# A change to a kernel

A Trainium2 kernel in Tile. Each change is traced through the code before it is run; then its result is given, and at the end why.

## The inputs

From the reference program:

~~~python
D_MODEL = 1024
BATCH = 1
SEQ = 128
DEPTH = 1
DEC_BATCH = 1
DEC_SEQ = 512
PAST_LEN = 128
GRID_W = 64
HEAD_DIM = 64
A_HEADS = 8
A_KV_HEADS = 2
B_HEADS = 8
A_WIDTH = A_HEADS * HEAD_DIM
A_KV_WIDTH = A_KV_HEADS * HEAD_DIM
B_WIDTH = B_HEADS * HEAD_DIM
D_FF = 4 * D_MODEL
WIN_H = 8
WIN_W = 16
Q_BLOCK = 128
ROPE_BASE = 10000.0
ROPE_PAIRS = HEAD_DIM // 4
RMS_EPS = 1e-6
N_MOD = 6
IN_SPLITS = (A_WIDTH, A_KV_WIDTH, A_KV_WIDTH, B_WIDTH, B_WIDTH, B_WIDTH, D_MODEL, D_MODEL)
IN_WIDTH = sum(IN_SPLITS)
SPLIT_POINTS = tuple(int(i) for i in np.cumsum(IN_SPLITS)[:-1])
NEG_INF = -1e30
kernel_name = 'hybrid_dit_gqa_natten_prefix_step'
_drawn_inputs = setup_inputs
def setup_inputs(seed: int = 0) -> dict:
    key = jax.random.key(seed)
    ks = jax.random.split(key, 24)
    nrm = jax.random.normal
    f32 = jnp.float32
    d = D_MODEL
    return {
        'x_prompt': nrm(ks[0], (BATCH, SEQ, d), f32),
        'x_sample': nrm(ks[1], (DEC_BATCH, DEC_SEQ, d), f32),
        'cache_a_k': nrm(ks[2], (DEC_BATCH, DEPTH, PAST_LEN, A_KV_HEADS, HEAD_DIM), f32),
        'cache_a_v': nrm(ks[3], (DEC_BATCH, DEPTH, PAST_LEN, A_KV_HEADS, HEAD_DIM), f32),
        'cache_b_k': nrm(ks[4], (DEC_BATCH, DEPTH, PAST_LEN, B_HEADS, HEAD_DIM), f32),
        'cache_b_v': nrm(ks[5], (DEC_BATCH, DEPTH, PAST_LEN, B_HEADS, HEAD_DIM), f32),
        'c': nrm(ks[6], (DEC_BATCH, d), f32),
        'c_ctx': nrm(ks[7], (d,), f32),
        'w_mod': nrm(ks[8], (DEPTH, d, N_MOD * d), f32) * (0.5 * d ** -0.5),
        'b_mod': nrm(ks[9], (DEPTH, N_MOD * d), f32) * 0.01,
        'norm1_g': 1.0 + 0.01 * nrm(ks[10], (DEPTH, d), f32),
        'norm2_g': 1.0 + 0.01 * nrm(ks[11], (DEPTH, d), f32),
        'w_in': nrm(ks[12], (DEPTH, d, IN_WIDTH), f32) * d ** -0.5,
        'q_norm_g': 1.0 + 0.01 * nrm(ks[13], (DEPTH, HEAD_DIM), f32),
        'k_norm_g': 1.0 + 0.01 * nrm(ks[14], (DEPTH, HEAD_DIM), f32),
        'nat_bias': nrm(ks[15], (DEPTH, B_HEADS, 2 * WIN_H - 1, 2 * WIN_W - 1), f32) * 0.1,
        'w_br_a': nrm(ks[16], (DEPTH, A_WIDTH, d), f32) * A_WIDTH ** -0.5,
        'w_br_b': nrm(ks[17], (DEPTH, B_WIDTH, d), f32) * B_WIDTH ** -0.5,
        'w_out': nrm(ks[18], (DEPTH, d, d), f32) * d ** -0.5,
        'w_mlp_in': nrm(ks[19], (DEPTH, d, D_FF), f32) * d ** -0.5,
        'w_mlp_out': nrm(ks[20], (DEPTH, D_FF, d), f32) * D_FF ** -0.5,
        'final_norm_g': 1.0 + 0.01 * nrm(ks[21], (d,), f32),
    }
def setup_inputs(seed=0):
    import zlib
    import numpy as np
    out = dict(_drawn_inputs(seed))
    spreads = {}
    factors = {'cache_a_k': 8.0,
     'cache_a_v': 8.0,
     'cache_b_k': 5.364,
     'cache_b_v': 4.339,
     'b_mod': 3.775,
     'norm1_g': 6.096,
     'norm2_g': 8.0,
     'q_norm_g': 8.0,
     'k_norm_g': 5.818,
     'nat_bias': 8.0,
     'final_norm_g': 5.519}
    for name, (base, spread) in spreads.items():
        noise = np.random.default_rng([zlib.crc32(name.encode()), seed]).standard_normal(out[name].shape)
        drawn = base * np.exp(spread * noise) if base else spread * noise
        out[name] = __import__('jax').numpy.asarray(drawn.astype(out[name].dtype))
    for name, factor in factors.items():
        out[name] = (out[name] * factor).astype(out[name].dtype)
    return out
~~~

## The kernel

This version passes the check below.

~~~python
import math
from contextlib import ExitStack
import numpy as np
import concourse.bass as bass
import concourse.tile as tile
from concourse import mybir
from concourse._compat import with_exitstack
F32 = mybir.dt.float32
F32R = mybir.dt.float32r
AF = mybir.ActivationFunctionType
OP = mybir.AluOpType
AX = mybir.AxisListType
P = 128
NT = 640
HT = 320
KT = 8
EPS = 1e-6
FIRST = (4, 5, 0)
AFILL = (1, 10, 2, 6, 3, 14)
BFILL = (11, 7, 15, 12, 8, 16, 13, 9, 17)
NR = 9
STEP = 1900
MANUAL = False
NG = 1
NBIAS = 1280
HALVES = (slice(0, HT), slice(HT, NT))
@with_exitstack
def trunk_layer(ctx: ExitStack, tc: tile.TileContext, xT, cT, cRow, wmodA, wmodB, bmod, gains, qkg, tabs, consts,
                cacheK, cacheV, bias, w_in, w_br, w_out, w1, w2, yT, akT, avT, bkT, bvT):
    nc = tc.nc
    PE, ACT, DVE = nc.tensor, nc.scalar, nc.vector
    if MANUAL:
        ctx.enter_context(tc.manual_schedule())
    cst = ctx.enter_context(tc.tile_pool(name="cst", bufs=1))
    sp = ctx.enter_context(tc.tile_pool(name="sp", bufs=1))
    wp = ctx.enter_context(tc.tile_pool(name="wp", bufs=1))
    hp_ = ctx.enter_context(tc.tile_pool(name="hp", bufs=1))
    pp = ctx.enter_context(tc.tile_pool(name="pp", bufs=1, space=bass.MemoryType.PSUM))
    phase = ExitStack()
    ctx.callback(phase.close)
    cur = {}
    def open_phase(name, nu):
        phase.close()
        cur["p"] = phase.enter_context(tc.tile_pool(name=name, bufs=1, reuse_waits="tile"))
        cur["nu"] = nu
        return cur["p"]
    def u(name, dt=F32):
        return cur["p"].tile([P, NT], dt, tag="u", bufs=cur["nu"], name=name)
    def u512(name, dt=F32, bufs=6):
        return cur["p"].tile([P, 512], dt, tag="r", bufs=bufs, name=name)
    def h_pair(name):
        return tuple(hp_.tile([P, NT], F32R, tag="h", bufs=16, name=name + x) for x in "hl")
    def o_tile(name, dt=F32):
        return hp_.tile([P, NT], dt, tag="o", bufs=9, name=name)
    def v_tile(name):
        return cur["p"].tile([P, NT], F32R, tag="v", bufs=26, name=name)
    def small(name, n=2, bufs=24):
        return sp.tile([P, n], F32, tag=f"s{n}", bufs=bufs, name=name)
    def ps_g():
        return pp.tile([P, 512], F32, tag="g", bufs=NG, name="pg")
    def ps_s():
        return pp.tile([P, 2, 512], F32, tag="s", bufs=2, name="pss")
    def ps_t():
        return pp.tile([P, 512], F32, tag="t", bufs=3 - NG, name="pt")
    def ps_o():
        return pp.tile([P, 512], F32, tag="o", bufs=1, name="po")
    def r32(ap):
        return ap.bitcast(F32)
    ACT.preload_act_table_set("natural_log_exp_and_others")
    p0 = open_phase("p0", 13)
    cc = cst.tile([P, KT, 2], F32, name="cc")
    nc.sync.dma_start(cc, cT)
    con = cst.tile([P, 2 * P + 2], F32, name="con")
    nc.sync.dma_start(con, consts)
    ident, blk, sel = con[:, 0:P], con[:, P:2 * P], con[0:4, 2 * P:2 * P + 2]
    gn = cst.tile([P, 3, KT], F32, name="gn")
    nc.sync.dma_start(gn, gains)
    bm = cst.tile([P, 48], F32, name="bm")
    nc.sync.dma_start(bm, bmod)
    qk_g = cst.tile([P, 2], F32, name="qk_g")
    nc.sync.dma_start(qk_g, qkg)
    ones = cst.tile([P, P], F32, name="ones")
    DVE.memset(ones, 1.0 / 1024.0)
    eps = cst.tile([P, 1], F32, name="eps")
    DVE.memset(eps, EPS)
    xs = []
    for f in range(KT):
        x = u(f"x{f}")
        nc.sync.dma_start(x, xT[:, f, :])
        xs.append(x)
    sc_e = cst.tile([P, KT, 2], F32, name="sc_e")
    ACT.activation(sc_e, cc, AF.Exp, scale=-1.0)
    DVE.tensor_scalar(sc_e, sc_e, 1.0, None, op0=OP.add)
    DVE.reciprocal(sc_e, sc_e)
    DVE.tensor_mul(sc_e, sc_e, cc)
    cst4 = cst.tile([P, KT, 4], F32R, name="cst4")
    ACT.activation(cst4[:, :, 0:2], sc_e, AF.Copy)
    DVE.tensor_sub(cst4[:, :, 2:4], sc_e, r32(cst4[:, :, 0:2]))
    b1 = cst.tile([P, 48], F32, name="b1")
    DVE.tensor_scalar(b1, bm, 1.0, None, op0=OP.add)
    def sq_add(acc, x, f, sl):
        if f == 0:
            ACT.activation(acc[:, sl], x[:, sl], AF.Square)
        else:
            q = u("sq")
            ACT.activation(q[:, sl], x[:, sl], AF.Square)
            DVE.tensor_add(acc[:, sl], acc[:, sl], q[:, sl])
    def rstd_half(acc, rstd, h):
        sl = HALVES[h]
        p = ps_t()
        PE.matmul(p[:, :HT], ones, acc[:, sl], start=True, stop=True)
        ACT.activation(rstd[:, sl], p[:, :HT], AF.Ln, bias=eps)
        ACT.activation(rstd[:, sl], rstd[:, sl], AF.Exp, scale=-0.5)
    acc = u("acc")
    rstd = u("rstd")
    for f in range(KT):
        sq_add(acc, xs[f], f, slice(0, NT))
    for h in range(2):
        rstd_half(acc, rstd, h)
    def w_order():
        for n in FIRST + AFILL:
            yield ("in", n), w_in[n]
        for n in BFILL:
            yield ("in", n), w_in[n]
        for n in range(KT):
            for key, src in ((("in", 18 + n), w_in[18 + n]), (("in", 26 + n), w_in[26 + n]), (("br", n), w_br[n])):
                if key[0] == "br" or key[1] not in BFILL:
                    yield key, src
        for n in range(KT):
            yield ("out", n), w_out[n]
        for c in range(4):
            for n in range(KT):
                yield ("w1", 8 * c + n), w1[8 * c + n]
            for n in range(KT):
                yield ("w2", 8 * c + n), w2[c, n]
    class Weights:
        def __init__(self):
            self.order = list(w_order())
            self.pos = {k: i for i, (k, _) in enumerate(self.order)}
            self.st, self.t = {}, {}
            self.nd = self.nc = self.live = 0
        def dma(self):
            if self.nd < len(self.order):
                st = wp.tile([P, KT, P], F32, tag="st", bufs=2, name="wst")
                nc.sync.dma_start(st, self.order[self.nd][1].rearrange("p (k n) -> p k n", k=KT))
                self.st[self.nd] = st
            self.nd += 1
        def conv(self):
            while self.nd <= min(self.nc + 1, len(self.order) - 1):
                self.dma()
            st = self.st.pop(self.nc)
            hi = wp.tile([P, KT, P], F32R, tag="wh", bufs=3, name="wh")
            lo = wp.tile([P, KT, P], F32R, tag="wl", bufs=3, name="wl")
            ACT.activation(hi, st, AF.Copy)
            DVE.tensor_sub(lo, st, r32(hi))
            self.t[self.nc] = (hi, lo)
            self.nc += 1
            self.live += 1
        def get(self, *key):
            i = self.pos[key]
            while self.nc <= i:
                self.conv()
            return self.t.pop(i)
        def done(self):
            self.live -= 1
            self.ahead()
        def ahead(self):
            if self.live < 3 and self.nc < len(self.order):
                self.conv()
    W = Weights()
    def gemm_k(ps, w, x, h, k, xk, first, last):
        wh, wl = w
        xh, xl = x[xk]
        sl = HALVES[h]
        PE.matmul(ps, wh[:, k], xh[:, sl], start=first, stop=False)
        PE.matmul(ps, wh[:, k], xl[:, sl], start=False, stop=False)
        PE.matmul(ps, wl[:, k], xh[:, sl], start=False, stop=last)
    def gemm(ps, w, x, h, ks=range(KT)):
        ks = list(ks)
        for i, k in enumerate(ks):
            gemm_k(ps, w, x, h, k, i if len(ks) < KT else k, i == 0, i == len(ks) - 1)
    def split(dst, src, sl=slice(None)):
        ACT.activation(dst[0][:, sl], src[:, sl], AF.Copy)
        DVE.tensor_sub(dst[1][:, sl], src[:, sl], r32(dst[0][:, sl]))
    SEGS = {0: ((slice(0, P), 0), (slice(P, HT), 1)), 1: ((slice(HT, NT), 1),)}
    def modulate(dst, xn, s, sh, h):
        hf = u("hf")
        for sl, g in SEGS[h]:
            ACT.activation(dst[0][:, sl], xn[:, sl], AF.Identity, scale=s[:, g:g + 1], bias=sh[:, g:g + 1])
            DVE.tensor_scalar(hf[:, sl], xn[:, sl], s[:, g:g + 1], sh[:, g:g + 1], op0=OP.mult, op1=OP.add)
        sl = HALVES[h]
        DVE.tensor_sub(dst[1][:, sl], hf[:, sl], r32(dst[0][:, sl]))
    W0 = [W.get("in", n) for n in FIRST]
    pa, pb = ps_s(), ps_s()
    g0, g1_ = ps_g(), ps_t()
    acc0 = [(pa[:, 0, :HT], pa[:, 1, :HT]), (pb[:, 0, :HT], pb[:, 1, :HT]), (g0[:, :HT], g1_[:, :HT])]
    H1 = []
    for f in range(KT):
        pm = ps_o()
        for q in range(4):
            st = p0.tile([P, 512], F32, tag="ms", bufs=6, name="ms")
            nc.sync.dma_start(st, wmodA[f, :, q * 512:(q + 1) * 512])
            mh = p0.tile([P, 512], F32R, tag="mh", bufs=5, name="mh")
            ml = p0.tile([P, 512], F32R, tag="ml", bufs=5, name="ml")
            ACT.activation(mh, st, AF.Copy)
            DVE.tensor_sub(ml, st, r32(mh))
            for kk in range(2):
                k = 2 * q + kk
                for w in (mh, ml):
                    PE.matmul(pm[0:4, :256], cst4[:, k], w[:, kk * 256:(kk + 1) * 256],
                              start=(k == 0 and w is mh), stop=(k == 7 and w is ml))
        mrow = p0.tile([4, 256], F32, tag="mrow", bufs=2, name="mrow")
        ACT.activation(mrow, pm[0:4, :256], AF.Copy)
        pt = ps_t()
        PE.matmul(pt[:, 0:2], mrow[:, 0:P], sel, start=True, stop=True)
        PE.matmul(pt[:, 2:4], mrow[:, P:2 * P], sel, start=True, stop=True)
        sh, s = small("sh1"), small("sc1")
        DVE.tensor_scalar(sh, pt[:, 0:2], bm[:, f:f + 1], None, op0=OP.add)
        DVE.tensor_scalar(s, pt[:, 2:4], b1[:, 8 + f:9 + f], gn[:, 0, f:f + 1], op0=OP.add, op1=OP.mult)
        xn = u("xn")
        DVE.tensor_mul(xn, xs[f], rstd)
        hp = h_pair(f"h{f}")
        for h in range(2):
            modulate(hp, xn, s, sh, h)
        H1.append(hp)
        for i in range(3):
            for h in range(2):
                gemm_k(acc0[i][h], W0[i], H1, h, f, f, f == 0, f == KT - 1)
    kp = open_phase("attn", 20)
    cos, sin = u512("cos", bufs=NR), u512("sin", bufs=NR)
    nc.sync.dma_start(cos, tabs[0])
    nc.sync.dma_start(sin, tabs[1])
    ck, cv = u("ck"), u("cv")
    nc.sync.dma_start(ck, cacheK)
    nc.sync.dma_start(cv, cacheV)
    SHUF = [(i + 16) % 32 for i in range(32)]
    def r_(name, dt=F32):
        return u512(name, dt, NR)
    def kt_tile(name):
        return kp.tile([P, 896], F32R, tag="k", bufs=8, name=name)
    def qk_norm(raw, g, h):
        sl = HALVES[h]
        sq = r_("qsq")
        ACT.activation(sq[:, :HT], raw[:, sl], AF.Square)
        pt = ps_t()
        PE.matmul(pt[:, :HT], blk, sq[:, :HT], start=True, stop=True)
        rs = r_("qrs")
        ACT.activation(rs[:, :HT], pt[:, :HT], AF.Ln, bias=eps)
        ACT.activation(rs[:, :HT], rs[:, :HT], AF.Exp, scale=-0.5)
        DVE.scalar_tensor_tensor(raw[:, sl], raw[:, sl], g, rs[:, :HT], op0=OP.mult, op1=OP.mult)
    def rope(raw):
        lat = raw[:, P:NT]
        rot, t = r_("rot"), r_("rt")
        DVE.stream_shuffle(rot, lat, SHUF)
        DVE.tensor_mul(rot, rot, sin)
        DVE.tensor_mul(t, lat, cos)
        DVE.tensor_add(lat, t, rot)
    def half(e):
        return slice(64 * e, 64 * e + 64)
    def q_part(qs, e, sl, src):
        ACT.activation(qs[half(e), sl], src[half(e)], AF.Copy, scale=0.125)
        DVE.scalar_tensor_tensor(qs[half(1 - e), sl], src[half(e)], 0.125, r32(qs[half(e), sl]),
                                 op0=OP.mult, op1=OP.subtract)
    def k_part(k, e, dst, src):
        s = src[half(e)]
        ACT.activation(k[0][half(e), dst], s, AF.Copy)
        DVE.tensor_sub(k[1][half(e), dst], s, r32(k[0][half(e), dst]))
    def k_dup(k, e, n):
        for t in k:
            nc.sync.dma_start(r32(t[half(1 - e), :n]), r32(t[half(e), :n]))
    def v_cols(v, t0, n):
        vv = v[:, t0 * 256:(t0 + n) * 256].rearrange("p (a b) -> p a b", b=P)
        return vv[:, :, 0:64], vv[:, :, 64:P]
    def v_stack(raw, cvp):
        v = kp.tile([P, 6 * 256], F32R, tag="V", bufs=2, name="vst")
        for t0, n in ((5, 1), (0, 4), (4, 1)):
            if t0 == 5:
                s = cvp
            else:
                s = ps_t()
                for j in range(n):
                    PE.transpose(s[:, j * P:(j + 1) * P], raw[:, (t0 + j) * P:(t0 + j + 1) * P], ident)
                s = s[:, :n * P]
            s = s.rearrange("p (a d) -> p a d", d=64)
            vh, vl = v_cols(v, t0, n)
            ACT.activation(vh, s, AF.Copy)
            DVE.tensor_sub(vl, s, r32(vh))
        return lambda t, e: v[:, t * 256 + e * P:t * 256 + (e + 1) * P]
    def p_split(pt, n):
        ph, pl = r_("ph", F32R), r_("pl", F32R)
        ACT.activation(ph[:, :n], pt[:, :n], AF.Copy)
        DVE.tensor_sub(pl[:, :n], pt[:, :n], r32(ph[:, :n]))
        return ph, pl
    def combine(dst, ps, n):
        t = r_("ct")
        ACT.activation(t[0:64, :n], ps[64:P], AF.Copy)
        DVE.tensor_add(dst, ps[0:64], t[0:64, :n])
    def normalise(p, sm):
        rc = small("rc", 1)
        DVE.reciprocal(rc, sm)
        DVE.tensor_scalar(p, p, rc, None, op0=OP.mult)
    class HeadA:
        nS, nT = 4, 5
        def __init__(self, hd):
            self.j, self.e, self.g = hd // 2, hd % 2, hd // 4
            self.need = ("aq", self.j)
        def S(self, qt):
            if qt == 0:
                self.p = []
            q = AQ[self.j][self.e][:, P + qt * P:P + (qt + 1) * P]
            kh, kl = AK[self.g]
            ps = ps_s()
            for j in range(2):
                c = slice(P + j * HT, P + (j + 1) * HT)
                PE.matmul(ps[:, j, :HT], q, kh[:, c], start=True, stop=False)
                PE.matmul(ps[:, j, :HT], q, kl[:, c], start=False, stop=True)
            p = u("pa")
            nm, sm = small("nm", 1), small("sm", 1)
            DVE.tensor_reduce(nm, ps[:, :, :HT], axis=AX.XY, op=OP.max, negate=True)
            ACT.activation(p.rearrange("p (a b) -> p a b", a=2), ps[:, :, :HT], AF.Exp, bias=nm, accum_out=sm)
            normalise(p, sm)
            self.p.append(p)
            return 540
        def T(self, t):
            pt = ps_t()
            for qt in range(4):
                PE.transpose(pt[:, qt * P:(qt + 1) * P], self.p[qt][:, t * P:(t + 1) * P], ident)
            ph, pl = p_split(pt, 512)
            def pv():
                if t == 0:
                    self.po = ps_o()
                v = AV(t + 1, self.g)
                PE.matmul(self.po, v, ph, start=(t == 0), stop=False)
                PE.matmul(self.po, v, pl, start=False, stop=(t == 4))
                if t == 4:
                    combine(AO[self.j][half(self.e), P:NT], self.po, 512)
                return 430
            return 250, pv
    BQ = ((P, 384, 1, 256), (P, 512, 0, 0), (384, 512, 0, 128), (512, 384, 1, 0))
    BL = (0, 0, 1, 2)
    BG = (((4, 0, 4),), ((0, 0, 2), (3, 2, 4)), ((1, 0, 3),), ((2, 1, 4),))
    class HeadB:
        nS, nT = 4, 4
        def __init__(self, hd):
            self.hd, self.j, self.e = hd, hd // 2, hd % 2
            self.need = ("b", self.j)
        def S(self, qt):
            if qt == 0:
                self.p = []
                self.bt = [u("bt") for _ in range(2)]
                for i in range(2):
                    nc.sync.dma_start(self.bt[i], bias[self.hd, :, i * NT:(i + 1) * NT])
            if qt % 2 == 0:
                self.ps = ps_s()
            ps = self.ps[:, qt % 2]
            kh, kl = BK[self.j][self.e]
            c0, w, bi, b0 = BQ[qt]
            q = BQS[self.j][self.e][:, P + qt * P:P + (qt + 1) * P]
            PE.matmul(ps[:, :w], q, kh[:, c0:c0 + w], start=True, stop=False)
            PE.matmul(ps[:, :w], q, kl[:, c0:c0 + w], start=False, stop=True)
            p = u("pb")
            mx, nm, sm = small("mx", 1), small("nm", 1), small("sm", 1)
            DVE.tensor_tensor_reduce(ps[:, :w], ps[:, :w], self.bt[bi][:, b0:b0 + w], 1.0, -3.0e38,
                                     OP.add, OP.max, accum_out=mx)
            DVE.tensor_scalar(nm, mx, -1.0, None, op0=OP.mult)
            ACT.activation(p[:, :w], ps[:, :w], AF.Exp, bias=nm, accum_out=sm)
            normalise(p[:, :w], sm)
            self.p.append(p)
            return 380
        def T(self, gi):
            pt = ps_t()
            c = 0
            for t, q0, q1 in BG[gi]:
                for qt in range(q0, q1):
                    k = (0, 0, 384, 256)[qt] if t == 4 else (P if qt < 2 else 0) + (t - BL[qt]) * P
                    PE.transpose(pt[:, c:c + P], self.p[qt][:, k:k + P], ident)
                    c += P
            ph, pl = p_split(pt, c)
            def pv():
                if gi == 0:
                    self.po = ps_o()
                c = 0
                for t, q0, q1 in BG[gi]:
                    n = (q1 - q0) * P
                    v = BV[self.j](5 if t == 4 else t + 1, self.e)
                    PE.matmul(self.po[:, q0 * P:q1 * P], v, ph[:, c:c + n], start=(gi == 0), stop=False)
                    PE.matmul(self.po[:, q0 * P:q1 * P], v, pl[:, c:c + n], start=False, stop=(gi == 3))
                    c += n
                if gi == 3:
                    combine(BO[self.j][half(self.e), P:NT], self.po, 512)
                return 400
            return 230, pv
    class CtxPair:
        nS, nT = 1, 1
        def __init__(self, mixer, j):
            self.mixer, self.j = mixer, j
            self.need = ("aq" if mixer == "a" else "b", j)
        def S(self, _):
            j = self.j
            if self.mixer == "a":
                qs, ks = AQ[j], (AK[j // 2],) * 2
            else:
                qs, ks = BQS[j], BK[j]
            ps = ps_s()
            for e in range(2):
                for i in range(2):
                    PE.matmul(ps[:, e, 0:256], qs[e][:, 0:P], ks[e][i][:, 0:256], start=(i == 0), stop=(i == 1))
            self.p = p = r_("pc")
            nm, sm, rc = small("cm"), small("cs"), small("cr")
            DVE.tensor_reduce(nm, ps[:, :, 0:P], axis=AX.X, op=OP.max, negate=True)
            for e in range(2):
                ACT.activation(p[:, e * P:(e + 1) * P], ps[:, e, 0:P], AF.Exp, bias=nm[:, e:e + 1],
                               accum_out=sm[:, e:e + 1])
            DVE.reciprocal(rc, sm)
            for e in range(2):
                DVE.tensor_scalar(p[:, e * P:(e + 1) * P], p[:, e * P:(e + 1) * P], rc[:, e:e + 1], None, op0=OP.mult)
            return 430
        def T(self, _):
            pt = ps_t()
            for e in range(2):
                PE.transpose(pt[:, e * P:(e + 1) * P], self.p[:, e * P:(e + 1) * P], ident)
            ph, pl = p_split(pt, 256)
            def pv():
                for e in range(1 if self.mixer == "a" else 2):
                    v, o = (AV(0, self.j // 2), AO) if self.mixer == "a" else (BV[self.j](0, e), BO)
                    po = ps_o()
                    PE.matmul(po[:, :256], v, ph[:, :256], start=True, stop=False)
                    PE.matmul(po[:, :256], v, pl[:, :256], start=False, stop=True)
                    for e2 in (0, 1) if self.mixer == "a" else (e,):
                        combine(o[self.j][half(e2), 0:P], po[:, e2 * P:(e2 + 1) * P], P)
                return 430
            return 110, pv
    AQ, BQS, BK, BV = {}, {}, {}, {}
    AO = [None] * 4
    BO = [None] * 4
    ready = set()
    def a_q_post(j, raw):
        for h in range(2):
            qk_norm(raw, qk_g[:, 0:1], h)
        rope(raw)
        AQ[j] = [u("qs", F32R) for _ in range(2)]
        for e in range(2):
            q_part(AQ[j][e], e, slice(0, NT), raw)
        ready.add(("aq", j))
    raws = []
    for i in range(3):
        raw = u("raw")
        for h in range(2):
            if h:
                DVE.tensor_copy(raw[:, HALVES[h]], acc0[i][h])
            else:
                ACT.activation(raw[:, HALVES[h]], acc0[i][h], AF.Copy)
        raws.append(raw)
    for _ in range(3):
        W.done()
    for h in range(2):
        qk_norm(raws[0], qk_g[:, 1:2], h)
    nc.sync.dma_start(akT, raws[0][:, 0:P])
    rope(raws[0])
    AK = []
    for e in range(2):
        k = (kt_tile("akh"), kt_tile("akl"))
        k_part(k, e, slice(NT, NT + P), ck[:, 0:P])
        k_part(k, e, slice(0, NT), raws[0])
        k_dup(k, e, NT + P)
        AK.append(k)
    a_q_post(0, raws[2])
    nc.sync.dma_start(avT, raws[1][:, 0:P])
    AV = v_stack(raws[1], cv[:, 0:P])
    def fill_tile(n):
        w = W.get("in", n)
        kind, j = ("aq", n) if n < 4 else ("bq", n - 6) if n < 10 else ("bk", n - 10) if n < 14 else ("bv", n - 14)
        raw = qs = ks = None
        for h in range(2):
            sl = HALVES[h]
            pg = ps_g()
            ps = pg[:, :HT]
            for k in range(KT):
                gemm_k(ps, w, H1, h, k, k, k == 0, k == KT - 1)
                yield 400
            if h == 1:
                W.done()
            if kind == "bq":
                if h == 0:
                    qs = [u("qs", F32R) for _ in range(2)]
                for e in range(2):
                    q_part(qs[e], e, sl, ps)
            else:
                if h == 0:
                    raw = u("raw")
                ACT.activation(raw[:, sl], ps, AF.Copy)
        if kind == "aq":
            a_q_post(j, raw)
        elif kind == "bq":
            BQS[j] = qs
        elif kind == "bk":
            nc.sync.dma_start(bkT[j], raw[:, 0:P])
            ckj = ck[:, (j + 1) * P:(j + 2) * P]
            BK[j] = []
            for e in range(2):
                k = (kt_tile("bkh"), kt_tile("bkl"))
                k_part(k, e, slice(P, 2 * P), ckj)
                k_part(k, e, slice(6 * P, 7 * P), ckj)
                k_part(k, e, slice(0, P), raw[:, 0:P])
                k_part(k, e, slice(2 * P, 6 * P), raw[:, P:NT])
                k_dup(k, e, 7 * P)
                BK[j].append(k)
        else:
            nc.sync.dma_start(bvT[j], raw[:, 0:P])
            BV[j] = v_stack(raw, cv[:, (j + 1) * P:(j + 2) * P])
            ready.add(("b", j))
    class Filler:
        def __init__(self):
            self.todo = list(AFILL + BFILL)
            self.allowed = len(AFILL)
            self.cur = None
            self.debt = 0
        def step(self):
            while True:
                if self.cur is None:
                    if not self.todo or not self.allowed:
                        return None
                    self.allowed -= 1
                    self.cur = fill_tile(self.todo.pop(0))
                c = next(self.cur, None)
                if c is not None:
                    return c
                self.cur = None
        def spend(self, ns):
            self.debt += ns
            while self.debt > 0:
                c = self.step()
                if c is None:
                    self.debt = 0
                    return
                self.debt -= c
        def until(self, what):
            while what not in ready and self.step() is not None:
                pass
            assert what in ready, what
    F = Filler()
    def attention(units):
        prev = pend = None
        for cur_u in units + [None]:
            if cur_u is not None:
                F.until(cur_u.need)
                if AO[cur_u.j] is None and not isinstance(cur_u, HeadB) and getattr(cur_u, "mixer", "a") == "a":
                    AO[cur_u.j] = o_tile(f"ao{cur_u.j}")
                elif isinstance(cur_u, HeadB) and BO[cur_u.j] is None:
                    BO[cur_u.j] = o_tile(f"bo{cur_u.j}")
                    F.allowed += 3
            steps = max(cur_u.nS if cur_u else 0, prev.nT if prev else 0)
            for i in range(steps):
                t, new = 0, None
                if prev is not None and i < prev.nT:
                    c, new = prev.T(i)
                    t += c
                if cur_u is not None and i < cur_u.nS:
                    t += cur_u.S(i)
                if pend is not None:
                    t += pend()
                pend = new
                F.spend(max(0, STEP - t))
            prev = cur_u
        if pend is not None:
            pend()
    units = []
    for j in range(4):
        units += [HeadA(2 * j), HeadA(2 * j + 1), CtxPair("a", j)]
    for j in range(4):
        units += [HeadB(2 * j), HeadB(2 * j + 1), CtxPair("b", j)]
    attention(units)
    mp = open_phase("late", 9)
    mods = cst.tile([P, 32, 2], F32, name="mods")
    def late_mods():
        cb = mp.tile([P, 2, 1024], F32, name="cb")
        for i in range(2):
            nc.sync.dma_start(cb[:, i], bass.AP(tensor=cRow.tensor, offset=cRow.offset + i * 1024,
                                                ap=[[0, P], [1, 1024]]))
            for q in range(2):
                c = cb[:, i, q * 512:(q + 1) * 512]
                t = mp.tile([P, 512], F32, tag="mt", bufs=1, name="cbt")
                ACT.activation(t, c, AF.Exp, scale=-1.0)
                ACT.activation(t, t, AF.Ln, bias=1.0)
                ACT.activation(t, t, AF.Exp, scale=-1.0)
                DVE.tensor_mul(c, c, t)
        for n in range(32):
            part = small("mp", 4, 4)
            for q in range(2):
                st = mp.tile([P, 512], F32, tag="ms", bufs=2, name="wmt")
                nc.sync.dma_start(st, wmodB[n, :, q * 512:(q + 1) * 512])
                for i in range(2):
                    t = mp.tile([P, 512], F32, tag="mt", bufs=1, name="mt")
                    DVE.scalar_tensor_tensor(t, st, 1.0, cb[:, i, q * 512:(q + 1) * 512], op0=OP.mult, op1=OP.mult,
                                             accum_out=part[:, 2 * q + i:2 * q + i + 1])
            DVE.tensor_add(mods[:, n], part[:, 0:2], part[:, 2:4])
            if 16 <= n < 24:
                DVE.tensor_scalar(mods[:, n], mods[:, n], b1[:, 16 + n:17 + n], gn[:, 1, n - 16:n - 15],
                                  op0=OP.add, op1=OP.mult)
            else:
                DVE.tensor_scalar(mods[:, n], mods[:, n], bm[:, 16 + n:17 + n], None, op0=OP.add)
            yield
    lm = late_mods()
    def mod(chunk, f):
        return mods[:, 8 * chunk + f]
    def sigmoid(ps):
        s = u("sg")
        ACT.activation(s[:, :HT], ps, AF.Exp, scale=-1.0)
        ACT.activation(s[:, :HT], s[:, :HT], AF.Ln, bias=1.0)
        ACT.activation(s[:, :HT], s[:, :HT], AF.Exp, scale=-1.0)
        return s
    class Units:
        n = 0
        def ps(self):
            self.n += 1
            if self.n % 3:
                if self.n % 3 == 1:
                    self.s = ps_s()
                return self.s[:, self.n % 3 - 1, :HT]
            return ps_g()[:, :HT]
    un = Units()
    AOS, BOS = [], []
    for j in range(4):
        for src, dst in ((AO[j], AOS), (BO[j], BOS)):
            d = (v_tile("osh"), o_tile("osl", F32R))
            split(d, src)
            dst.append(d)
    M = []
    for n in range(KT):
        wa, wb, wr = W.get("in", 18 + n), W.get("in", 26 + n), W.get("br", n)
        m = (v_tile("mh"), v_tile("ml"))
        sg = {}
        for i, w in enumerate((wa, wb)):
            for h in range(2):
                ps = un.ps()
                gemm(ps, w, H1, h)
                sg[i, h] = sigmoid(ps)
            W.done()
        for h in range(2):
            sl = HALVES[h]
            for i, src in enumerate((AOS, BOS)):
                ps = un.ps()
                gemm(ps, wr, src, h, range(4 * i, 4 * i + 4))
                DVE.tensor_mul(sg[i, h][:, :HT], ps, sg[i, h][:, :HT])
            DVE.tensor_add(sg[0, h][:, :HT], sg[0, h][:, :HT], sg[1, h][:, :HT])
            ACT.activation(m[0][:, sl], sg[0, h][:, :HT], AF.Copy)
            DVE.tensor_sub(m[1][:, sl], sg[0, h][:, :HT], r32(m[0][:, sl]))
        W.done()
        M.append(m)
        for _ in range(3):
            next(lm)
    def order(n, tail):
        a = [(i, h) for i in range(n - tail) for h in range(2)]
        return a + [(i, h) for h in range(2) for i in range(n - tail, n)]
    X1 = {}
    acc2 = u("acc2")
    Wt = {}
    for n, h in order(KT, 3):
        if n not in Wt:
            Wt[n] = W.get("out", n)
            X1[n] = o_tile(f"x1_{n}")
            nc.sync.dma_start(X1[n], xT[:, n, :])
        ps = un.ps()
        gemm(ps, Wt[n], M, h)
        if h:
            W.done()
        off = HALVES[h].start
        for sl, g in SEGS[h]:
            DVE.scalar_tensor_tensor(X1[n][:, sl], ps[:, sl.start - off:sl.stop - off], mod(0, n)[:, g:g + 1],
                                     X1[n][:, sl], op0=OP.mult, op1=OP.add)
        sq_add(acc2, X1[n], n, HALVES[h])
    rstd2 = u("rstd2")
    H2 = [h_pair(f"hh{f}") for f in range(KT)]
    for h in range(2):
        rstd_half(acc2, rstd2, h)
        for f in range(KT):
            xn = u("xn2")
            DVE.tensor_mul(xn[:, HALVES[h]], X1[f][:, HALVES[h]], rstd2[:, HALVES[h]])
            modulate(H2[f], xn, mod(2, f), mod(1, f), h)
    acc3 = u("acc3")
    for c in range(4):
        hid = [(v_tile("hidh"), v_tile("hidl")) for _ in range(KT)]
        Wt = {}
        units = [(i, h) for i in range(KT) for h in range(2)]
        if c == 0:
            units = [(i, h) for h in range(2) for i in range(3)] + units[6:]
        for n, h in units:
            if n not in Wt:
                Wt[n] = W.get("w1", 8 * c + n)
            ps = un.ps()
            gemm(ps, Wt[n], H2, h)
            if h:
                W.done()
            sl = HALVES[h]
            r = u("rl")
            ACT.activation(r[:, :HT], ps, AF.Relu)
            ACT.activation(hid[n][0][:, sl], r[:, :HT], AF.Square)
            DVE.tensor_mul(r[:, :HT], r[:, :HT], r[:, :HT])
            DVE.tensor_sub(hid[n][1][:, sl], r[:, :HT], r32(hid[n][0][:, sl]))
            if c == 0 and h == 0:
                next(lm)
        Wt = {}
        for n, h in order(KT, 3 if c == 3 else 0):
            if n not in Wt:
                Wt[n] = W.get("w2", 8 * c + n)
            ps = un.ps()
            gemm(ps, Wt[n], hid, h)
            if h:
                W.done()
            off = HALVES[h].start
            for sl, g in SEGS[h]:
                DVE.scalar_tensor_tensor(X1[n][:, sl], ps[:, sl.start - off:sl.stop - off], mod(3, n)[:, g:g + 1],
                                         X1[n][:, sl], op0=OP.mult, op1=OP.add)
            if c == 3:
                sq_add(acc3, X1[n], n, HALVES[h])
    rstd3 = u("rstd3")
    for h in range(2):
        rstd_half(acc3, rstd3, h)
        for f in range(KT):
            sl = HALVES[h]
            y = u("y")
            DVE.scalar_tensor_tensor(y[:, sl], X1[f][:, sl], gn[:, 2, f:f + 1], rstd3[:, sl], op0=OP.mult, op1=OP.mult)
            nc.sync.dma_start(yT[:, f, sl], y[:, sl])
def _tiles(w, n0, n1):
    K = w.shape[0]
    w = w[:, n0:n1].reshape(K // P, P, (n1 - n0) // P, P)
    return np.ascontiguousarray(w.transpose(2, 1, 0, 3)).reshape((n1 - n0) // P, P, K)
def _rope_tables():
    t = np.arange(512)
    col, row = t // 8, t % 8
    inv = (10000.0 ** (-np.arange(16, dtype=np.float64) / 16))
    ang = np.zeros((P, 512))
    sgn = np.zeros((P, 1))
    for p in range(P):
        d = p % 64
        ang[p] = (row if d < 32 else col) * inv[d % 16]
        sgn[p] = -1.0 if d % 32 < 16 else 1.0
    return np.stack([np.cos(ang), np.sin(ang) * sgn]).astype(np.float32)
def _bias_index():
    MASK, ZERO = 15 * 31, 15 * 31 + 1
    def block(qc0, kc0, kcn):
        q, k = np.arange(P)[:, None], np.arange(kcn * 8)[None, :]
        cq, rq = qc0 + q // 8, q % 8
        ck, rk = kc0 + k // 8, k % 8
        cs = np.clip(cq - 8, 0, 48)
        ok = (ck >= cs) & (ck < cs + 16)
        idx = (rk - rq + 7) * 31 + np.clip(ck - cq + 15, 0, 30)
        return np.where(ok, idx, MASK)
    z = np.full((P, P), ZERO)
    return np.concatenate([z, block(16, 0, 48), z, block(48, 32, 32), z, block(0, 0, 32)], axis=1)
def _host(i):
    a = {k: np.asarray(v) for k, v in i.items()}
    f = np.float32
    x = np.concatenate([a["x_prompt"][0], a["x_sample"][0].reshape(8, 64, 1024).transpose(1, 0, 2).reshape(512, 1024)])
    feat = lambda t: np.ascontiguousarray(t.T.reshape(KT, P, -1).transpose(1, 0, 2))
    cvec = np.stack([a["c_ctx"], a["c"][0]])
    wm = a["w_mod"][0]
    sh = _tiles(wm, 0, 1024).reshape(8, P, 8, P)
    sc = _tiles(wm, 1024, 2048).reshape(8, P, 8, P)
    wmodA = np.concatenate([sh, sc], axis=3).reshape(8, P, 2048)
    wmodB = np.ascontiguousarray(wm[:, 2048:].T).reshape(32, P, 1024)
    col = lambda v: np.ascontiguousarray(v.reshape(-1, P).T)
    gains = np.stack([col(a["norm1_g"][0]), col(a["norm2_g"][0]), col(a["final_norm_g"])], axis=1)
    qkg = np.stack([np.tile(a["q_norm_g"][0], 2), np.tile(a["k_norm_g"][0], 2)], axis=1)
    con = np.zeros((P, 2 * P + 2), f)
    con[:, 0:P] = np.eye(P)
    con[0:64, P:P + 64] = 1.0 / 64
    con[64:P, P + 64:2 * P] = 1.0 / 64
    for r in range(4):
        con[r, 2 * P + r % 2] = 1.0
    keys = np.concatenate([a["cache_a_k"][0, 0].reshape(P, P), a["cache_b_k"][0, 0].reshape(P, 512)], axis=1)
    cacheK = np.ascontiguousarray(keys.T.reshape(5, P, P).transpose(1, 0, 2)).reshape(P, NT)
    cacheV = np.concatenate([a["cache_a_v"][0, 0].reshape(P, P), a["cache_b_v"][0, 0].reshape(P, 512)], axis=1)
    nb = a["nat_bias"][0].reshape(8, 15 * 31)
    nb = np.concatenate([nb, np.tile(np.array([[-1e30, 0.0]], f), (8, 1))], axis=1)
    bias = nb[:, _bias_index()]
    wbr = np.concatenate([_tiles(a["w_br_a"][0], 0, 1024), _tiles(a["w_br_b"][0], 0, 1024)], axis=2)
    w2 = a["w_mlp_out"][0].reshape(4, 1024, 1024)
    arrays = dict(
        xT=feat(x), cT=feat(cvec), cRow=cvec, wmodA=wmodA, wmodB=wmodB, bmod=col(a["b_mod"][0]), gains=gains, qkg=qkg,
        tabs=_rope_tables(), consts=con, cacheK=cacheK, cacheV=cacheV, bias=bias,
        w_in=_tiles(a["w_in"][0], 0, 4352), w_br=wbr, w_out=_tiles(a["w_out"][0], 0, 1024),
        w1=_tiles(a["w_mlp_in"][0], 0, 4096), w2=np.stack([_tiles(w2[c], 0, 1024) for c in range(4)]),
    )
    return {k: np.ascontiguousarray(v) for k, v in arrays.items()}
_OUTS = dict(yT=(P, KT, NT), akT=(P, P), avT=(P, P), bkT=(4, P, P), bvT=(4, P, P))
def kernel(**inputs):
    import concourse.bacc as _bacc
    from concourse.bass_utils import run_bass_kernel_spmd as _run
    nc = _bacc.Bacc("TRN2", target_bir_lowering=False, num_devices=1)
    arrays = _host(inputs)
    args = [nc.dram_tensor(k, v.shape, mybir.dt.from_np(v.dtype), kind="ExternalInput").ap() for k, v in arrays.items()]
    args += [nc.dram_tensor(k, s, F32, kind="ExternalOutput").ap() for k, s in _OUTS.items()]
    with tile.TileContext(nc) as tc:
        trunk_layer(tc, *args)
    r = _run(nc, [arrays], core_ids=[0])
    o = {k: np.asarray(r.results[0][k]) for k in _OUTS}
    y = o["yT"].transpose(2, 1, 0).reshape(NT, 1024)
    yp = np.ascontiguousarray(y[:P])[None]
    ys = np.ascontiguousarray(y[P:].reshape(64, 8, 1024).transpose(1, 0, 2)).reshape(1, 512, 1024)
    ak = np.ascontiguousarray(o["akT"].T).reshape(1, 1, P, 2, 64)
    av = np.ascontiguousarray(o["avT"].T).reshape(1, 1, P, 2, 64)
    bk = np.ascontiguousarray(o["bkT"].transpose(2, 0, 1)).reshape(1, 1, P, 8, 64)
    bv = np.ascontiguousarray(o["bvT"].transpose(2, 0, 1)).reshape(1, 1, P, 8, 64)
    return yp, ys, ak, av, bk, bv
~~~

## The check

Each version is built for the chip and then run in the instruction-level simulator with its race detector on. The run must end, and the outputs must be finite and agree with the reference within bounds. A version can fail by a data race, a semaphore race, a deadlock, NaN or inf, wrong values, a read of memory that it has not written, or a refusal by the build. The simulator fills memory that was never written with NaN and refuses most reads of bytes that still belong to an earlier tile. Tile gives a tile its slot at its first write; tiles of one tag take their slots in the order in which the code first writes them, while other ready work may be reordered; a deadlock over slots is found when the kernel is built.

## Change 1, to the kernel above

~~~diff
--- before.py
+++ after.py
@@ -21,7 +21,6 @@
 NR = 9
 STEP = 1900
 MANUAL = False
-NG = 1
 NBIAS = 1280
 HALVES = (slice(0, HT), slice(HT, NT))
 @with_exitstack
@@ -29,6 +28,7 @@
                 cacheK, cacheV, bias, w_in, w_br, w_out, w1, w2, yT, akT, avT, bkT, bvT):
     nc = tc.nc
     PE, ACT, DVE = nc.tensor, nc.scalar, nc.vector
+    MISC = nc.gpsimd
     if MANUAL:
         ctx.enter_context(tc.manual_schedule())
     cst = ctx.enter_context(tc.tile_pool(name="cst", bufs=1))
@@ -57,11 +57,11 @@
     def small(name, n=2, bufs=24):
         return sp.tile([P, n], F32, tag=f"s{n}", bufs=bufs, name=name)
     def ps_g():
-        return pp.tile([P, 512], F32, tag="g", bufs=NG, name="pg")
+        return pp.tile([P, 512], F32, tag="g", bufs=2, name="pg")
     def ps_s():
-        return pp.tile([P, 2, 512], F32, tag="s", bufs=2, name="pss")
+        return pp.tile([P, 512], F32, tag="s", bufs=3, name="pss")
     def ps_t():
-        return pp.tile([P, 512], F32, tag="t", bufs=3 - NG, name="pt")
+        return pp.tile([P, 512], F32, tag="t", bufs=2, name="pt")
     def ps_o():
         return pp.tile([P, 512], F32, tag="o", bufs=1, name="po")
     def r32(ap):
@@ -191,9 +191,8 @@
         sl = HALVES[h]
         DVE.tensor_sub(dst[1][:, sl], hf[:, sl], r32(dst[0][:, sl]))
     W0 = [W.get("in", n) for n in FIRST]
-    pa, pb = ps_s(), ps_s()
-    g0, g1_ = ps_g(), ps_t()
-    acc0 = [(pa[:, 0, :HT], pa[:, 1, :HT]), (pb[:, 0, :HT], pb[:, 1, :HT]), (g0[:, :HT], g1_[:, :HT])]
+    b0 = [f() for f in (ps_s, ps_s, ps_s, ps_g, ps_g, ps_t)]
+    acc0 = [(b0[2 * i][:, :HT], b0[2 * i + 1][:, :HT]) for i in range(3)]
     H1 = []
     for f in range(KT):
         pm = ps_o()
@@ -267,7 +266,7 @@
         DVE.tensor_sub(k[1][half(e), dst], s, r32(k[0][half(e), dst]))
     def k_dup(k, e, n):
         for t in k:
-            nc.sync.dma_start(r32(t[half(1 - e), :n]), r32(t[half(e), :n]))
+            MISC.dma_start(r32(t[half(1 - e), :n]), r32(t[half(e), :n]))
     def v_cols(v, t0, n):
         vv = v[:, t0 * 256:(t0 + n) * 256].rearrange("p (a b) -> p a b", b=P)
         return vv[:, :, 0:64], vv[:, :, 64:P]
@@ -309,15 +308,18 @@
                 self.p = []
             q = AQ[self.j][self.e][:, P + qt * P:P + (qt + 1) * P]
             kh, kl = AK[self.g]
-            ps = ps_s()
+            ps = [ps_s(), ps_s()]
+            p = u("pa")
+            n2, s2, nm, sm = small("n2"), small("s2"), small("nm", 1), small("sm", 1)
             for j in range(2):
                 c = slice(P + j * HT, P + (j + 1) * HT)
-                PE.matmul(ps[:, j, :HT], q, kh[:, c], start=True, stop=False)
-                PE.matmul(ps[:, j, :HT], q, kl[:, c], start=False, stop=True)
-            p = u("pa")
-            nm, sm = small("nm", 1), small("sm", 1)
-            DVE.tensor_reduce(nm, ps[:, :, :HT], axis=AX.XY, op=OP.max, negate=True)
-            ACT.activation(p.rearrange("p (a b) -> p a b", a=2), ps[:, :, :HT], AF.Exp, bias=nm, accum_out=sm)
+                PE.matmul(ps[j][:, :HT], q, kh[:, c], start=True, stop=False)
+                PE.matmul(ps[j][:, :HT], q, kl[:, c], start=False, stop=True)
+                DVE.tensor_reduce(n2[:, j:j + 1], ps[j][:, :HT], axis=AX.X, op=OP.max, negate=True)
+            DVE.tensor_tensor(nm, n2[:, 0:1], n2[:, 1:2], op=OP.min)
+            for j in range(2):
+                ACT.activation(p[:, HALVES[j]], ps[j][:, :HT], AF.Exp, bias=nm, accum_out=s2[:, j:j + 1])
+            DVE.tensor_add(sm, s2[:, 0:1], s2[:, 1:2])
             normalise(p, sm)
             self.p.append(p)
             return 540
@@ -344,15 +346,14 @@
         def __init__(self, hd):
             self.hd, self.j, self.e = hd, hd // 2, hd % 2
             self.need = ("b", self.j)
+        def prefetch(self):
+            self.bt = [u("bt") for _ in range(2)]
+            for i in range(2):
+                MISC.dma_start(self.bt[i], bias[self.hd, :, i * NT:(i + 1) * NT])
         def S(self, qt):
             if qt == 0:
                 self.p = []
-                self.bt = [u("bt") for _ in range(2)]
-                for i in range(2):
-                    nc.sync.dma_start(self.bt[i], bias[self.hd, :, i * NT:(i + 1) * NT])
-            if qt % 2 == 0:
-                self.ps = ps_s()
-            ps = self.ps[:, qt % 2]
+            ps = ps_s()
             kh, kl = BK[self.j][self.e]
             c0, w, bi, b0 = BQ[qt]
             q = BQS[self.j][self.e][:, P + qt * P:P + (qt + 1) * P]
@@ -401,10 +402,10 @@
                 qs, ks = AQ[j], (AK[j // 2],) * 2
             else:
                 qs, ks = BQS[j], BK[j]
-            ps = ps_s()
+            ps = ps_s().rearrange("p (a b) -> p a b", a=2)
             for e in range(2):
                 for i in range(2):
-                    PE.matmul(ps[:, e, 0:256], qs[e][:, 0:P], ks[e][i][:, 0:256], start=(i == 0), stop=(i == 1))
+                    PE.matmul(ps[:, e], qs[e][:, 0:P], ks[e][i][:, 0:256], start=(i == 0), stop=(i == 1))
             self.p = p = r_("pc")
             nm, sm, rc = small("cm"), small("cs"), small("cr")
             DVE.tensor_reduce(nm, ps[:, :, 0:P], axis=AX.X, op=OP.max, negate=True)
@@ -455,7 +456,7 @@
         W.done()
     for h in range(2):
         qk_norm(raws[0], qk_g[:, 1:2], h)
-    nc.sync.dma_start(akT, raws[0][:, 0:P])
+    MISC.dma_start(akT, raws[0][:, 0:P])
     rope(raws[0])
     AK = []
     for e in range(2):
@@ -465,7 +466,7 @@
         k_dup(k, e, NT + P)
         AK.append(k)
     a_q_post(0, raws[2])
-    nc.sync.dma_start(avT, raws[1][:, 0:P])
+    MISC.dma_start(avT, raws[1][:, 0:P])
     AV = v_stack(raws[1], cv[:, 0:P])
     def fill_tile(n):
         w = W.get("in", n)
@@ -494,7 +495,7 @@
         elif kind == "bq":
             BQS[j] = qs
         elif kind == "bk":
-            nc.sync.dma_start(bkT[j], raw[:, 0:P])
+            MISC.dma_start(bkT[j], raw[:, 0:P])
             ckj = ck[:, (j + 1) * P:(j + 2) * P]
             BK[j] = []
             for e in range(2):
@@ -506,7 +507,7 @@
                 k_dup(k, e, 7 * P)
                 BK[j].append(k)
         else:
-            nc.sync.dma_start(bvT[j], raw[:, 0:P])
+            MISC.dma_start(bvT[j], raw[:, 0:P])
             BV[j] = v_stack(raw, cv[:, (j + 1) * P:(j + 2) * P])
             ready.add(("b", j))
     class Filler:
@@ -549,6 +550,11 @@
                 elif isinstance(cur_u, HeadB) and BO[cur_u.j] is None:
                     BO[cur_u.j] = o_tile(f"bo{cur_u.j}")
                     F.allowed += 3
+                nxt = [x for x in units[units.index(cur_u) + 1:] if isinstance(x, HeadB)][:1]
+                if isinstance(cur_u, (HeadB, CtxPair)) and nxt and not hasattr(nxt[0], "bt"):
+                    nxt[0].prefetch()
+                if isinstance(cur_u, HeadB) and not hasattr(cur_u, "bt"):
+                    cur_u.prefetch()
             steps = max(cur_u.nS if cur_u else 0, prev.nT if prev else 0)
             for i in range(steps):
                 t, new = 0, None
@@ -613,11 +619,7 @@
         n = 0
         def ps(self):
             self.n += 1
-            if self.n % 3:
-                if self.n % 3 == 1:
-                    self.s = ps_s()
-                return self.s[:, self.n % 3 - 1, :HT]
-            return ps_g()[:, :HT]
+            return (ps_g if self.n % 5 < 2 else ps_s)()[:, :HT]
     un = Units()
     AOS, BOS = [], []
     for j in range(4):
~~~

### Trace

1. The diff, hunk by hunk.
   - `NG` goes, and `MISC = nc.gpsimd` appears.
   - PSUM tags become "g" 2 slots, "s" 3 slots of [P,512], "t" 2, "o" 1.
   - `acc0` is built from `b0`, six single-bank tiles.
   - `k_dup`, the stores to akT, avT, bkT and bvT, and the bias loads move to the gpsimd queue.
   - `HeadA.S` uses two "s" tiles, with `n2`, `s2`, `nm` and `sm`.
   - `HeadB.S` takes one "s" tile per step, and its `bt` loads move to `prefetch`.
   - `CtxPair.S` puts both heads into one bank.
   - `attention` calls `prefetch`, using tag "u" with 20 slots.
   - `Units.ps` alternates "g" and "s".

2. PSUM space. The old sum is 1 + 2·2 + 2 + 1 = 8 banks. The new sum is 2 + 3 + 2 + 1 = 8. A [P,512] F32 tile is 2 KiB, one bank, and the Trainium skill's PSUM page gives 8 banks per partition. It fits exactly. `NG` was used only in `ps_g` and `ps_t`, and both are rewritten.

3. Phase p0. `b0` is s, s, s, g, g, t. Can the long-lived "t" tile starve the `pt` tiles? `rstd_half` writes two "t" tiles, both released by `ACT.activation(rstd[:, sl], p[:, :HT], AF.Ln, bias=eps)`. At f=0 `pt` is written first and `b0[5]` is written later by `gemm_k`. At f=1 `pt` needs the slot of f=0's `pt`, whose readers `sh` and `s` come before it. At f=7 the same holds. One "t" slot keeps rotating, and `pm` uses "o". After the loop the copies into `raws` read all six accumulators before `qk_norm` asks for another "t" tile. No cycle.

4. `HeadA.S`. Three "s" slots, two tiles per call. At qt=0 slots 0 and 1 are written. At qt=1 slot 2 is free and the other tile waits for an Exp of qt=0, which precedes it in code. At qt=3 the rotation is the same.
   - Is `nm` right? `n2` columns are −max of each half; `DVE.tensor_tensor(nm, n2[:, 0:1], n2[:, 1:2], op=OP.min)` gives the smaller negative, which is −max over all 640 keys.
   - `s2[:, j:j + 1]` receives each half's sum and `sm` adds them. Each column is written by its reduce or Exp before the add reads it.
   - `HALVES` covers 0–320 and 320–640, so all of `p` is written before `normalise` and `T`.
   - Both inputs of each small DVE operation come from one tile at partition 0, so their quadrants agree.
   - Tag "s2" has 24 slots and each tile dies within its call.

5. `CtxPair.S`. `ps_s().rearrange("p (a b) -> p a b", a=2)` gives [P,2,256], and `ps[:, e]` is 256 wide, matching `ks[e][i][:, 0:256]`. Does the second head's `start` damage the first head's scores? On the PSUM page `first_mm` clears written bits over the whole bank but not data. Head 0's group (i=0, i=1) is complete before head 1's i=0, and no later matmul adds to columns 0–255. Head 0's data stays and can be read by the reduce. Two heads open at once would lose a partial sum, but the loop nests i inside e. The suspicion closes.

6. `HeadB.S`. One tile per call, `w` at most 512. The four calls rotate through three slots, and each tile's last reader is the Exp in its own call. `self.ps` is no longer read elsewhere.

7. `prefetch` and tag "u": can live tiles exceed 20? The condition `isinstance(cur_u, (HeadB, CtxPair))` already fires at `CtxPair("a", 0)`, so the first head's two `bt` tiles live through nearly all of mixer A. Count there.
   - Spending per unit: head 0 gives 4·1360 = 5440, head 1 gives 4370, the context pair 5670, so j=0 ends at 15480. Each later j adds 14510. A fill tile costs 16·400 = 6400, in the order aq1, bk0, aq2, bq0, aq3, bv0.
   - Head 3 (about 19950 to 24320): `ck`, `cv` 2; `bt` 2; AQ1 2; AQ2 2; BQS0 2 (made at about 22400); `pa` of heads 2 and 3, 8. Total 18.
   - Head 5 (about 34460 to 38830): 2 + 2 + AQ2 2 + AQ3 2 + BQS0 2 + 8 + the `raw` of bv0, 1. Total 19.
   - Heads 6 and 7: fills are exhausted, `allowed` is 0; 2 + 2 + 2 + 2 + 8 = 16.
   The peak is 19 of 20, one slot spare.

8. Tag "u" in mixer B. HeadB 0 prefetches HeadB 1. At HeadB 1: `ck`, `cv` 2; `bt` of 1 and 2, 4; BQS0 2; `raw` 1. For `pb`, `T(2)` ends p[0] and `T(3)` ends the rest before `S(3)` writes, so at most 6 are live. Total 15. The last HeadB finds `nxt` empty. The peak stays at step 7's 19.

9. Is every `bt` loaded before its read? HeadB 0 at ctx a0, HeadB k+1 at HeadB k; the final `not hasattr(cur_u, "bt")` catches any other. `units` is the parameter of `attention`, and `cur_u` is not None in that branch. Both halves of 640 columns are loaded. `bi`, `b0` and `w` reach at most 256+384 = 640 and 0+512. In bounds, and DMA-written first.

10. gpsimd DMAs. The DMA page ties casts and accumulates to this queue, and allows plain copies. `k_dup` passes `r32` on both sides, F32 to F32, so there is no cast, and its halves of partitions are disjoint. The stores read `raw[:, 0:P]`, all SBUF, no PSUM. Does moving queues drop an order? Tile derives waits from accesses: `k_part` writes before `k_dup`, and the matmuls on the other half wait for the DMA. A `rope` write touches columns P onwards, disjoint from the akT store.

11. `Units.ps`. n = 1 gives g; 2, 3, 4 give s; 5, 6 give g; 7, 8, 9 give s. Every returned tile is consumed by a sigmoid, a multiply, a Relu or an X1 update before the next call. Two "g" and three "s" slots cannot lock.

12. Forecast. No step found a fault. The riskiest new access is the early `bt` DMA into tag "u", held from `CtxPair("a", 0)` to HeadB 0; it closes on the count of 19 against `open_phase("attn", 20)`. The remaining risk is a miscounted fill boundary in that margin of one slot. A pass is expected.

Verdict before the run: it passes the check (chance of passing: 86 in 100).

### Result

The version passed the check.

## Why change 1 passed

A near version deadlocked:

~~~text
DeadlockException: Deadlock detected!
Tile wh_849 (needed by I-851, InstActivation from kernel.py::154) is waiting for a slot of tag 'wh' (without tag= or offset=, a tile's tag is its name) of pool 'wp' (bufs=3); all of that tag's slots are held by wh_150, wh_156, wh_162.
Tile pt_295 (needed by I-296, InstMatmult from kernel.py::215) is waiting for a slot of tag 't' of pool 'pp' (bufs=1); all of that tag's slots are held by pt_169.
Tile po_498 (needed by I-505, InstMatmult from kernel.py::210) is waiting for a slot of tag 'o' of pool 'pp' (bufs=1); all of that tag's slots are held by po_416.
[cut]
~~~

From that version to this one (the hunks that bear on the fault; 11 others are left out):

~~~diff
--- before.py
+++ after.py
@@ -20,7 +20,6 @@
 BFILL = (11, 7, 15, 12, 8, 16, 13, 9, 17)
 NR = 9
-STEP = 1300
+STEP = 1900
 MANUAL = False
-NG = 2
 NBIAS = 1280
 HALVES = (slice(0, HT), slice(HT, NT))
@@ -58,9 +58,9 @@
         return sp.tile([P, n], F32, tag=f"s{n}", bufs=bufs, name=name)
     def ps_g():
-        return pp.tile([P, 512], F32, tag="g", bufs=NG, name="pg")
+        return pp.tile([P, 512], F32, tag="g", bufs=2, name="pg")
     def ps_s():
-        return pp.tile([P, 2, 512], F32, tag="s", bufs=2, name="pss")
+        return pp.tile([P, 512], F32, tag="s", bufs=3, name="pss")
     def ps_t():
-        return pp.tile([P, 512], F32, tag="t", bufs=3 - NG, name="pt")
+        return pp.tile([P, 512], F32, tag="t", bufs=2, name="pt")
     def ps_o():
         return pp.tile([P, 512], F32, tag="o", bufs=1, name="po")
@@ -192,7 +192,6 @@
         DVE.tensor_sub(dst[1][:, sl], hf[:, sl], r32(dst[0][:, sl]))
     W0 = [W.get("in", n) for n in FIRST]
-    pa, pb = ps_s(), ps_s()
-    g0, g1_ = ps_g(), ps_t()
-    acc0 = [(pa[:, 0, :HT], pa[:, 1, :HT]), (pb[:, 0, :HT], pb[:, 1, :HT]), (g0[:, :HT], g1_[:, :HT])]
+    b0 = [f() for f in (ps_s, ps_s, ps_s, ps_g, ps_g, ps_t)]
+    acc0 = [(b0[2 * i][:, :HT], b0[2 * i + 1][:, :HT]) for i in range(3)]
     H1 = []
     for f in range(KT):
~~~

The place that could most easily break is PSUM tag "t" in phase p0. `g1_`, now `b0[5]`, is written by `gemm_k` at f=0 and is read only after f=7, so it holds one "t" slot while every later f needs another for `pt`. The line that keeps this right is `ps_t` with `bufs=2`: one slot for the accumulator, one rotating.

The near version had `NG = 2` and `bufs=3 - NG`, one slot. Its message says pt_295 waits while pt_169 holds the only slot. Counting creations in the loop body gives 82 per f (po_416 to po_498), so pt_295 is f=1's `pt` and I-296 its first matmul; pt_169 is `g1_`, made just before the loop. f=1's `pt` waits for `g1_`, whose last matmul is at f=7, behind that `pt`.

The other lines follow: two `mrow` slots stay held, so po_416 (f=3) is not evacuated and po_498 waits; wh_150, wh_156 and wh_162 are the FIRST weights, still needed.

The deciding rule is Tile's slot rule, seen in code and message. The kernel before the change had `NG = 1`, so also two "t" slots. To keep two "g" slots as well within 8 banks, "s" shrinks from 4 banks to 3. The near version's deadlock gives no program.

On a chip. No chip run of this version is shown, and a pass in the simulator leaves that open.

The trace in hindsight. Step 3 decided it: it asks whether the long-lived "t" tile can starve `pt` and closes on the remaining slot that rotates. That is what the near version lacked.

Step 9 has one false count. It says the bias columns "reach at most 256+384 = 640 and 0+512"; `(384, 512, 0, 128)` reaches 128+512 = 640 in the first half. The bound of 640 still holds.

The recounts of step 7 (15480, 14510, peak 19 of 20) and step 8 (6 live `pb`, total 15) agree with the code. The pass settles the doubt in step 12 about that one-slot margin in the build, and the queue moves of step 10 in the simulator. No step rested on left-out lines.

To carry over. When a change redistributes PSUM slots between tags, count for each tag the tiles held across a whole loop, and check that a slot remains for the tile each iteration writes.
